# Merging of the pool and delta-net branches: gated pool tiles loaded by plain DMA and added on the Vector engine, gate loads and last-quarter copies rescheduled

A Trainium2 kernel in raw Bass, reviewed for correctness before it was run.

## The reference

~~~python
import jax
import jax.numpy as jnp
from jax import lax
import numpy as np
D_MODEL = 2048
BATCH = 1
SEQ = 512
DEPTH = 1
N_META = 16
POOL_GROUPS = 4
POOL_WINDOWS = (2, 4, 8, 16)
POOL_WIDTH = D_MODEL // 2
POOL_GROUP_DIM = POOL_WIDTH // POOL_GROUPS
DN_HEADS = 16
DN_HEAD_DIM = 128
DN_WIDTH = DN_HEADS * DN_HEAD_DIM
CONV_WIDTH = 4
CHUNK = 64
NORM_EPS = 1e-6
IN_SPLIT_SIZES = (POOL_WIDTH, POOL_WIDTH, DN_WIDTH, DN_WIDTH, DN_WIDTH, DN_WIDTH, DN_HEADS, DN_HEADS, D_MODEL, D_MODEL)
IN_COLS = 2 * POOL_WIDTH + 4 * DN_WIDTH + 2 * DN_HEADS + 2 * D_MODEL
kernel_name = "hybrid_pool_gated_deltanet_block"
def rmsnorm(x, w):
    xf = x.astype(jnp.float32)
    y = xf * lax.rsqrt(jnp.mean(xf * xf, axis=-1, keepdims=True) + NORM_EPS)
    return (y * w.astype(jnp.float32)).astype(x.dtype)
def l2norm(x):
    return x * lax.rsqrt(jnp.sum(x * x, axis=-1, keepdims=True) + NORM_EPS)
def causal_multiscale_pool(u, mix_w, scale):
    Bsz, L, _ = u.shape
    uf = u.astype(jnp.float32)
    csum = jnp.concatenate([jnp.zeros((Bsz, 1, POOL_WIDTH), jnp.float32), jnp.cumsum(uf, axis=1)], axis=1)
    t = jnp.arange(1, L + 1)
    pooled = []
    for gi, w in enumerate(POOL_WINDOWS):
        c = csum[..., gi * POOL_GROUP_DIM:(gi + 1) * POOL_GROUP_DIM]
        lag = jnp.pad(c, ((0, 0), (w, 0), (0, 0)))[:, :L + 1]
        cnt = jnp.minimum(t, w).astype(jnp.float32)[None, :, None]
        pooled.append((c[:, 1:] - lag[:, 1:]) / cnt)
    pooled = jnp.concatenate(pooled, axis=-1) - uf
    pooled = pooled.reshape(Bsz, L, POOL_GROUPS, POOL_GROUP_DIM)
    mixed = jnp.einsum('blgc,gcd->blgd', pooled, mix_w.astype(jnp.float32)).reshape(Bsz, L, POOL_WIDTH)
    return mixed * scale.astype(jnp.float32)
def causal_depthwise_conv_silu(x, w):
    K = w.shape[0]
    L = x.shape[1]
    xp = jnp.pad(x, ((0, 0), (K - 1, 0), (0, 0)))
    y = xp[:, K - 1:K - 1 + L] * w[K - 1]
    for kk in range(K - 1):
        y = y + xp[:, kk:kk + L] * w[kk]
    return jax.nn.silu(y)
def chunk_gated_delta_rule(q, k, v, beta, g):
    Bsz, Lp, H, Dk = q.shape
    Dv = v.shape[-1]
    N = Lp // CHUNK
    def to_chunks(t):
        return jnp.moveaxis(t.reshape((Bsz, N, CHUNK) + t.shape[2:]), 3, 1)
    q, k, v, beta, g = to_chunks(q), to_chunks(k), to_chunks(v), to_chunks(beta), to_chunks(g)
    gcum = jnp.cumsum(g, axis=-1)
    causal = jnp.tril(jnp.ones((CHUNK, CHUNK), bool))
    strict = jnp.tril(jnp.ones((CHUNK, CHUNK), bool), -1)
    diff = gcum[..., :, None] - gcum[..., None, :]
    decay = jnp.where(causal, jnp.exp(jnp.where(causal, diff, 0.0)), 0.0)
    k_beta = k * beta[..., None]
    v_beta = v * beta[..., None]
    lmat = jnp.where(strict, jnp.einsum('bhncd,bhnsd->bhncs', k_beta, k) * decay, 0.0)
    eye = jnp.eye(CHUNK, dtype=jnp.float32)
    tmat = lax.linalg.triangular_solve(eye + lmat, jnp.broadcast_to(eye, lmat.shape), left_side=True, lower=True)
    u_c = jnp.einsum('bhncs,bhnsd->bhncd', tmat, v_beta)
    w_c = jnp.einsum('bhncs,bhnsd->bhncd', tmat, k_beta * jnp.exp(gcum)[..., None])
    qk = jnp.where(causal, jnp.einsum('bhncd,bhnsd->bhncs', q, k) * decay, 0.0)
    q_dec = q * jnp.exp(gcum)[..., None]
    k_dec = k * jnp.exp(gcum[..., -1:] - gcum)[..., None]
    g_last = jnp.exp(gcum[..., -1])
    def step(S, xs):
        u_i, w_i, q_i, k_i, qk_i, gl_i = xs
        v_new = u_i - jnp.einsum('bhcd,bhde->bhce', w_i, S)
        o_i = jnp.einsum('bhcd,bhde->bhce', q_i, S) + jnp.einsum('bhcs,bhse->bhce', qk_i, v_new)
        S = S * gl_i[..., None, None] + jnp.einsum('bhcd,bhce->bhde', k_i, v_new)
        return S, o_i
    xs = tuple(jnp.moveaxis(t, 2, 0) for t in (u_c, w_c, q_dec, k_dec, qk, g_last))
    S0 = jnp.zeros((Bsz, H, Dk, Dv), jnp.float32)
    _, o = lax.scan(step, S0, xs)
    o = jnp.transpose(o, (1, 0, 3, 2, 4))
    return o.reshape(Bsz, Lp, H, Dv)
def gated_deltanet_branch(q, k, v, z, b, a, conv_w, A_log, dt_bias, norm_w):
    Bsz, L, _ = q.shape
    qkv = causal_depthwise_conv_silu(jnp.concatenate([q, k, v], axis=-1), conv_w)
    q, k, v = jnp.split(qkv.astype(jnp.float32), 3, axis=-1)
    heads = lambda t: t.reshape(Bsz, L, DN_HEADS, DN_HEAD_DIM)
    q = l2norm(heads(q)) * (DN_HEAD_DIM ** -0.5)
    k = l2norm(heads(k))
    v = heads(v)
    beta = jax.nn.sigmoid(b.astype(jnp.float32))
    g = -jnp.exp(A_log.astype(jnp.float32)) * jax.nn.softplus(a.astype(jnp.float32) + dt_bias.astype(jnp.float32))
    pad = (-N_META) % CHUNK
    front = lambda t: jnp.pad(t, ((0, 0), (pad, 0)) + ((0, 0),) * (t.ndim - 2))
    o = chunk_gated_delta_rule(front(q), front(k), front(v), front(beta), front(g))[:, pad:]
    o = rmsnorm(o, norm_w) * jax.nn.silu(heads(z.astype(jnp.float32)))
    return o.reshape(Bsz, L, DN_WIDTH)
def hybrid_layer(h, norm_w, w_in, conv_w, A_log, dt_bias, pool_mix, pool_scale, dn_norm_w, w_pool_out, w_dn_out, w_o):
    xn = rmsnorm(h, norm_w)
    proj = xn @ w_in
    splits = np.cumsum(IN_SPLIT_SIZES[:-1]).tolist()
    u_pool, z_pool, q, k, v, z_dn, b, a, gate_pool, gate_dn = jnp.split(proj, splits, axis=-1)
    y_pool = (causal_multiscale_pool(u_pool, pool_mix, pool_scale) * jax.nn.silu(z_pool.astype(jnp.float32))).astype(h.dtype)
    y_dn = gated_deltanet_branch(q, k, v, z_dn, b, a, conv_w, A_log, dt_bias, dn_norm_w).astype(h.dtype)
    merged = jax.nn.sigmoid(gate_pool) * (y_pool @ w_pool_out) + jax.nn.sigmoid(gate_dn) * (y_dn @ w_dn_out)
    return h + merged @ w_o
def setup_inputs(seed: int = 0) -> dict:
    key = jax.random.key(seed)
    ks = jax.random.split(key, 14)
    nrm = jax.random.normal
    x = nrm(ks[0], (BATCH, SEQ, D_MODEL), jnp.float32)
    meta_tokens = nrm(ks[1], (N_META, D_MODEL), jnp.float32)
    norm_w = 1.0 + 0.02 * nrm(ks[2], (DEPTH, D_MODEL), jnp.float32)
    w_in = nrm(ks[3], (DEPTH, D_MODEL, IN_COLS), jnp.float32) * D_MODEL ** -0.5
    conv_w = nrm(ks[4], (DEPTH, CONV_WIDTH, 3 * DN_WIDTH), jnp.float32) * CONV_WIDTH ** -0.5
    A_log = jnp.log(jax.random.uniform(ks[5], (DEPTH, DN_HEADS), jnp.float32, minval=1.0, maxval=16.0))
    dt = jnp.exp(jax.random.uniform(ks[6], (DEPTH, DN_HEADS), jnp.float32, minval=float(np.log(1e-3)), maxval=float(np.log(1e-1))))
    dt_bias = dt + jnp.log(-jnp.expm1(-dt))
    pool_mix = nrm(ks[7], (DEPTH, POOL_GROUPS, POOL_GROUP_DIM, POOL_GROUP_DIM), jnp.float32) * POOL_GROUP_DIM ** -0.5
    pool_scale = 1.0 + 0.02 * nrm(ks[8], (DEPTH, POOL_WIDTH), jnp.float32)
    dn_norm_w = 1.0 + 0.02 * nrm(ks[9], (DEPTH, DN_HEAD_DIM), jnp.float32)
    w_pool_out = nrm(ks[10], (DEPTH, POOL_WIDTH, D_MODEL), jnp.float32) * POOL_WIDTH ** -0.5
    w_dn_out = nrm(ks[11], (DEPTH, DN_WIDTH, D_MODEL), jnp.float32) * DN_WIDTH ** -0.5
    w_o = nrm(ks[12], (DEPTH, D_MODEL, D_MODEL), jnp.float32) * D_MODEL ** -0.5
    final_norm_w = 1.0 + 0.02 * nrm(ks[13], (D_MODEL,), jnp.float32)
    return {"x": x, "meta_tokens": meta_tokens, "norm_w": norm_w, "w_in": w_in, "conv_w": conv_w,
            "A_log": A_log, "dt_bias": dt_bias, "pool_mix": pool_mix, "pool_scale": pool_scale,
            "dn_norm_w": dn_norm_w, "w_pool_out": w_pool_out, "w_dn_out": w_dn_out, "w_o": w_o,
            "final_norm_w": final_norm_w}
def reference(x, meta_tokens, norm_w, w_in, conv_w, A_log, dt_bias, pool_mix, pool_scale, dn_norm_w, w_pool_out, w_dn_out, w_o, final_norm_w):
    Bsz = x.shape[0]
    meta = jnp.broadcast_to(meta_tokens.astype(x.dtype)[None], (Bsz, N_META, D_MODEL))
    h = jnp.concatenate([meta, x], axis=1)
    for i in range(DEPTH):
        h = hybrid_layer(h, norm_w[i], w_in[i], conv_w[i], A_log[i], dt_bias[i], pool_mix[i], pool_scale[i],
                         dn_norm_w[i], w_pool_out[i], w_dn_out[i], w_o[i])
    return rmsnorm(h[:, N_META:], final_norm_w)
_drawn_inputs = setup_inputs
def setup_inputs(seed=0):
    import zlib
    import numpy as np
    out = dict(_drawn_inputs(seed))
    spreads = {}
    factors = {'norm_w': 4.377, 'pool_scale': 8.0, 'dn_norm_w': 8.0, 'final_norm_w': 2.777}
    for name, (base, spread) in spreads.items():
        noise = np.random.default_rng([zlib.crc32(name.encode()), seed]).standard_normal(out[name].shape)
        drawn = base * np.exp(spread * noise) if base else spread * noise
        out[name] = jnp.asarray(drawn.astype(out[name].dtype))
    for name, factor in factors.items():
        out[name] = (out[name] * factor).astype(out[name].dtype)
    return out
~~~

## The kernel before

This version passed the check below.

Parts that the change does not touch are left out, as marked.

~~~python
from contextlib import ExitStack
import concourse.bass as bass
from concourse import mybir
F32 = mybir.dt.float32
F32R = mybir.dt.float32r
ALU = mybir.AluOpType
ACT = mybir.ActivationFunctionType
AX_X = mybir.AxisListType.X
P = 128
D = 2048
SEQ = 512
META = 16
T = SEQ + META
HALF = SEQ // 2
MH = META // 2
TH = HALF + MH
KT = D // P
KH = KT // 2
PW = 1024
GROUPS = 4
GD = PW // GROUPS
WINDOWS = (2, 4, 8, 16)
HEADS = 16
PAIRS = HEADS // 2
HD = 128
DNW = HEADS * HD
TAPS = 4
C = 128
NCH = SEQ // C
SLOTS = 2 * NCH
XC = SLOTS * C
XCM = XC + 2 * META
BS = 16
NB = C // BS
NBLK = SLOTS * NB + 2
BROW = BS * C + BS
LOWC = 64
EPS = 1e-6
NEG = -3.0e4
COL_U, COL_ZP = 0, PW
COL_Q, COL_K, COL_V, COL_Z = 2 * PW, 2 * PW + DNW, 2 * PW + 2 * DNW, 2 * PW + 3 * DNW
COL_BA = 2 * PW + 4 * DNW
COL_GATE = COL_BA + 2 * HEADS
CW = 256
UK = 8
CB = 512
NCB = D // CB
NEXT = 0
ORDER = (7, 6, 2, 5, 4, 3, NEXT)
ORDER_LAST = (7, 6, 2, 5, 4, 3)
ORDER_EARLY = (7, 6, 2, 5, 4, NEXT, 3)
ORDER_ALONE = (NEXT,)
EIGHT_FIRST = ("eight products, its own P1 first",)
EIGHT_SECOND = ("eight products, B22 first",)
EIGHT = ("eight products",)
REST = ((4, 1, "b"), (4, 5, "c"), (5, 1, "b"), (5, 5, "c"), (6, 3, "c"), (6, 2, "b"), (7, 3, "c"), (7, 2, "b"),
# ... lines 57 to 72 left out
AHEAD = 4
RINGS = 5
HK = KH // 2
CP_PAIR0 = 2 * GROUPS
CP_GATE0 = CP_PAIR0 + 4 * PAIRS
NGATE = 2 * D // CW
TABLES_AT = 2
NCP = CP_GATE0 + NGATE
PRE = NCP
DN0 = PRE + 1
END = DN0 + D // CW
RA, RB, RE, RF = range(4)
# ... lines 85 to 109 left out
def finished(b):
    return b - (b > PRE)
def base_of(b):
    return counted(b, "chunk")
ALL_CHUNKS = base_of(NCP)
ALL_SPLITS = counted(NCP, "split")
# ... lines 116 to 129 left out
CI = 0
CUP = CI + P
CEPS = CUP + C
CODD = CEPS + 1
NCONST = CODD + 1
CU, CONES = NCONST, NCONST + P
CSEL = CONES + P
CZERO = CSEL + P
NZERO = -(-NBLK * BROW // P)
NCOLS = CZERO + NZERO
NTILE_CONV = 3 * HEADS
ROW_NORM, ROW_PS, ROW_DN = 2 * NTILE_CONV, 2 * NTILE_CONV + KT, 2 * NTILE_CONV + KT + PW // P
NROW_A, NROW_B = ROW_DN + 1, 2 * NTILE_CONV
BETA, GCUM, NEG_EG, EG, EDEC, GL = range(6)
NKIND = 6
NSLOT = SLOTS + 2
# ... lines 146 to 162 left out
def build(nc, x, meta_tokens, norm_w, w_in, conv_w, A_log, dt_bias, pool_mix, pool_scale, dn_norm_w,
          w_pool_out, w_dn_out, w_o, final_norm_w, consts, out):
    gates_d = nc.dram_tensor("gates_scratch", (2 * D, SEQ), F32, kind="Internal").ap()
    y_d = nc.dram_tensor("branch_scratch", (PW + DNW, SEQ), F32, kind="Internal").ap()
    g_d = nc.dram_tensor("gate_sum_scratch", (PAIRS, NSLOT, C), F32, kind="Internal").ap()
    head_d = nc.dram_tensor("head_scratch", (PAIRS, 8, P, T), F32, kind="Internal").ap()
    gram_d = nc.dram_tensor("gram_scratch", (P, NZERO), F32, kind="Internal").ap()
    pool_d = nc.dram_tensor("pool_out_scratch", (D, SEQ), F32, kind="Internal").ap()
    inv_d = [nc.dram_tensor(f"inverse_scratch{i}", (P, NZERO), F32, kind="Internal").ap() for i in range(2)]
    outer = ExitStack()
    with outer:
        def tensors(stack):
            def sb(name, shape, dt=F32):
                return stack.enter_context(nc.sbuf_tensor(name, shape, dt))
            return sb
        def sem(name):
            return outer.enter_context(nc.semaphore(name))
# ... lines 180 to 190 left out
        XA = KH * TH
        DW = 12288
        X_AT = DW
        RAW_AT = X_AT + 14 * XA
        RING_AT = RAW_AT + 4 * KH * P
        SNAP_AT = RING_AT + RINGS * 2 * HK * P
        class Layout:
            def __init__(self):
                self.stack, self.at = ExitStack(), 0
            def tensor(self, name, shape, dt=F32):
# ... lines 201 to 204 left out
                return self.stack.enter_context(nc.sbuf_tensor(name, [P] + list(shape), dt))
            def skip_to(self, column):
                assert column >= self.at, (column, self.at)
                if column > self.at:
                    self.tensor(f"skip{self.stack_id}_{self.at}", [column - self.at])
            def close(self):
                self.stack.close()
        def layout(number):
            made = Layout()
            made.stack_id = number
# ... lines 215 to 237 left out
        XPLACE = (1, 7, 6, 4, 2, 5, 3)
# ... lines 239 to 315 left out
        lay.skip_to(2 * UK * SEQ)
        yd = lay.tensor("yd", [2, 2, 2, SEQ])
        lay.close()
        unit_raw = [part.rearrange("p s k c -> p (s k c)").rearrange("p (k c) -> p k c", c=CW) for part in (raw[:, 0:2, :, :], raw[:, 2:4, :, :])]
        unit_raw += [uraw[:, :, :]]
        lay = layout(5)
        merged = lay.tensor("merged", [KT, SEQ])
        g1 = lay.tensor("g1", [2, 2, SEQ])
        mh_first = lay.tensor("mh_first", [4, SEQ], F32R)
        lay.close()
        def set_at(product_of):
            return X_AT + 2 * XA * XPLACE.index(product_of)
        lay = layout(7)
        xsum = {}
        for product_of in XPLACE:
            if product_of > 3:
                lay.skip_to(set_at(product_of) + XA)
                xsum[product_of] = lay.tensor(f"xsum{product_of}", [KH, TH])
        lay.close()
        lay = layout(6)
        ml = lay.tensor("ml", [KT, SEQ], F32R)
        mh_last = lay.tensor("mh_last", [4, SEQ], F32R)
        cw_raw, cw_high, cw_low = {}, {}, {}
        for product_of in XPLACE:
            lay.skip_to(set_at(product_of))
# ... lines 341 to 352 left out
        CW_SETS = (6, 2, 5, 4)
# ... lines 354 to 360 left out
        pj = [outer.enter_context(nc.psum_tensor(f"pj{i}", [P, 2, 512], F32)) for i in range(2)]
        pg = [outer.enter_context(nc.psum_tensor(f"pg{i}", [P, 512], F32)) for i in range(3)]
        pt = outer.enter_context(nc.psum_tensor("pt", [P, 512], F32))
# ... lines 364 to 400 left out
        x_mm, x_ready, y_mm, s_ready = sem("x_mm"), sem("x_ready"), sem("y_mm"), sem("s_ready")
        t_mm, t_ready = sem("t_mm"), sem("t_ready")
        ks_mm, qs_mm, r_ready, tr_mm, vn_ready = sem("ks_mm"), sem("qs_mm"), sem("r_ready"), sem("tr_mm"), sem("vn_ready")
        st_mm, st_upd, qkv_mm, o_inter, o_ready = sem("st_mm"), sem("st_upd"), sem("qkv_mm"), sem("o_inter"), sem("o_ready")
        o_ssq, o_var, o_sqrt, o_rstd, o_fac = sem("o_ssq"), sem("o_var"), sem("o_sqrt"), sem("o_rstd"), sem("o_fac")
        o_scaled, o_tr, y_ready, y_stored = sem("o_scaled"), sem("o_tr"), sem("y_ready"), sem("y_stored")
        pe_gate = sem("pe_gate")
        yraw_loaded = sem("yraw_loaded")
        g0_loaded = [sem(f"g0_loaded{i}") for i in range(3)]
        unit_done, unit_stored = sem("unit_done"), sem("unit_stored")
        yd_loaded = [sem("yd_loaded0"), sem("yd_loaded1")]
        g1_loaded = [sem("g1_loaded0"), sem("g1_loaded1")]
        mg_step, mg_done = sem("mg_step"), [sem("mg_done0"), sem("mg_done1")]
        m_hi, m_lo = sem("m_hi"), sem("m_lo")
        w_hi, w_lo, w_used, c_done, res_done = sem("w_hi"), sem("w_lo"), sem("w_used"), sem("c_done"), sem("res_done")
        res_loaded, fnw_loaded, c_ssq = sem("res_loaded"), sem("fnw_loaded"), sem("c_ssq")
        weighed, scaled_low, scaled_high = sem("weighed"), sem("scaled_low"), sem("scaled_high")
        fin_sum, fin_sqrt, fin_rstd, out_stored = sem("fin_sum"), sem("fin_sqrt"), sem("fin_rstd"), sem("out_stored")
        TILE_ROWS = [META] + [P] * 4
        def slot(t, i):
            return t[:, i * C:(i + 1) * C]
        def head(t, h):
            return t[:, h * NCH * C:(h + 1) * NCH * C].rearrange("p (n c) -> p n c", c=C)
        def slots(t):
            return t[:, 0:XC].rearrange("p (i c) -> p i c", c=C)
# ... lines 426 to 435 left out
        NSTEP = 2
        Q0 = W0 + 7
        TOK_ROUNDS = {G0: [("k", i) for i in range(0, 4)], G0 + 1: [("k", i) for i in range(4, 8)],
# ... lines 439 to 441 left out
        TOK_STEPS = sorted(TOK_ROUNDS)
        TOK_COPIES = {m + (V0 <= m < Q0): m for m in TOK_STEPS}
        META_TOK, ALL_TOK = 2 * SLOTS + 4, 3 * SLOTS + 4
# ... lines 445 to 447 left out
        QUARTERS = [slice(32 * b, 32 * b + 32) for b in range(4)]
        PAIRED = [(QUARTERS[0], QUARTERS[1]), (QUARTERS[2], QUARTERS[3])]
# ... lines 450 to 460 left out
        NUNIT = D // P
        SET_SUMS = ((7, "f12", "f22"), (6, "x7", "f11"), (5, "f12", "f11"), (4, "x6", "f21"))
        SET_SPLITS = (1, 2, 3, 7, 6, 5, 4)
        STAGE = len(SET_SUMS) + len(SET_SPLITS)
        STEPS_AT, STEPS = 2, 4
        C_SPLITS = (6, 7, 8, 9)
# ... lines 467 to 469 left out
        Y_HI, Y_LO = 14, 12
        SET_HI, SET_LO, SET_SUM = Y_HI + UK, Y_LO + UK, 8
        C_SPLIT, C_USED, C_LOADED = 2 * NUNIT, NUNIT, (48, 64, 16, 0)
# ... lines 473 to 478 left out
            return yd[:, q % 2, k_half, :, HALF * half:HALF * (half + 1)]
        def set_own(what, q):
            return set_source({1: "f11", 2: "f21", 3: "f22"}.get(what, f"x{what}"), q)
        def set_steps(n):
            first = STEPS * (n - STEPS_AT)
            return [(s // STAGE, s % STAGE) for s in range(first, first + STEPS) if 0 <= s < 4 * STAGE]
        def unit_buffer(n):
            return 2 if n < 2 else n // 2 % 2
        def unit_ring(n):
            return (2, 0)[n % 2]
        def unit_gate(n):
            return (n + 2) % 3
        def m_ready(k):
            return mg_done[k // 2 % 2], 32 * (k // 4 + 1)
        def c0_of(kind):
            return {"u": 0, "k": 0, "v": 0, "q": 4}.get(kind, MH)
        POOL_KINDS, PAIR_KINDS, GATE_KINDS = ("u", "zp"), ("k", "q", "v", "z"), ("gate", "gate")
        PAIR_HOOKS = 28 * len(PAIR_KINDS)
        def delta_step(h):
            return h // 2 if h % 2 == 0 else None
        def table_step(h):
            return next((m for m in range(16) if 7 * m // 4 == h), None)
        def snapped(b, which):
            return counted(b, "snap") + {"s1": 1, "s4": 2, "s2": 3, "half": 2}[which]
        def added(b, which):
            if eight(b):
# ... lines 505 to 543 left out
        def _(sp):
# ... lines 545 to 557 left out
            for slot, quarter in ((RA, 11), (RE, 12), (RB, 21), (RF, 22)):
                load_raw(slot, quarter, COL_U)
            sp.dma_start(wba[:, 0:KT, :], w_in[0, :, COL_BA:COL_GATE].rearrange("(k p) c -> p k c", p=P)).then_inc(ba_loaded, 16)
            sp.dma_start(sums[:, :, :], consts[:, CU:CU + 3 * P].rearrange("p (i c) -> p i c", i=3)).then_inc(ba_loaded, 16)
            sp.dma_start(al[:, 0, :], A_log.broadcast_to([P, HEADS])).then_inc(ba_loaded, 16)
            sp.dma_start(al[:, 1, :], dt_bias.broadcast_to([P, HEADS])).then_inc(ba_loaded, 16)
            def load_kq(d):
                for c in range(2):
                    sp.wait_ge(head_stored[c], 64 * d + 32)
                sp.wait_ge(pe_chunk, base_of(CP_PAIR0 + 4 * d + 3))
                sp.dma_start(kq[:, :, :, :].rearrange("p a h t -> p (a h) t"),
                             head_d[bass.ds(d, 1), 0:4, :, :].rearrange("d a p t -> p (d a) t")).then_inc(kq_loaded, 16)
# ... lines 570 to 647 left out
            load_unit(3)
            sp.wait_ge(x_lo, SET_LO + 3)
            load_stage(2)
            sp.wait_ge(w_lo, 12)
            load_unit(4)
            sp.wait_ge(x_lo, SET_LO + len(SET_SPLITS) + 3)
            load_stage(3)
            for jp in range(5, NUNIT // 2):
                sp.wait_ge(w_lo, 4 * jp - 4)
                load_unit(jp)
            for units, pieces in ((NUNIT - 2, ((RA, 11), (buffer_of(DN0, DN0 % 2, 7), 21))),
                                  (NUNIT, ((RF, 22), (buffer_of(DN0, DN0 % 2, 2), 12)))):
                sp.wait_ge(w_lo, 2 * units)
                for slot, quarter in pieces:
                    load_raw(slot, quarter, 0, w_dn_out)
            for b in range(DN0, END - 1):
                block_loads(b, b % 2, (b + 1 - DN0) * CW, None, w_dn_out)
            def load_c(u):
                if u < 4:
                    sp.wait_ge(pe_chunk, base_of(END - 1) + 2 * (u // 2))
                else:
                    sp.wait_ge(w_lo, C_SPLIT + 4 * (u - 4) + 4)
                blk, part = u // 4, u % 4
                sp.dma_start(rawc[u % 4],
                             w_o[0, part * 4 * P:(part + 1) * 4 * P, blk * CB:(blk + 1) * CB].rearrange("(k p) c -> p k c", p=P)
                             ).then_inc(w_loaded[u % 4], 16)
            for u in range(4):
                load_c(u)
            sp.wait_ge(pe_chunk, base_of(END))
            x_rows = x[0].rearrange("(n p) d -> p n d", p=P)
            for i in range(2):
                sp.dma_start(res[:, :, i * 1024:(i + 1) * 1024], x_rows[:, :, i * 1024:(i + 1) * 1024]).then_inc(res_loaded, 16)
            sp.wait_ge(add_done, counted(END, "add"))
            sp.dma_start(fnw[:, :], final_norm_w.unsqueeze(0).broadcast_to([P, D])).then_inc(fnw_loaded, 16)
            for u in range(4, 4 * NCB):
                load_c(u)
            for n in range(4):
                sp.wait_ge(scaled_low, n + 1)
                sp.dma_start(out[0, n * P:(n + 1) * P, 0:1024], res[:, n, 0:1024]).then_inc(out_stored, 16)
                sp.wait_ge(scaled_high, 2 * n + 2)
                sp.dma_start(out[0, n * P:(n + 1) * P, 1024:D], res[:, n, 1024:D]).then_inc(out_stored, 16)
            sp.wait_ge(out_stored, 16 * 8)
        @block.tensor
        def _(pe):
            def product(dst, lhs, rhs, start, stop):
                return pe.matmul(dst, lhs, rhs, start=start, stop=stop)
            def eight_products(b, par, kind, kind_next, hook):
# ... lines 695 to 700 left out
                for chunk, (at_split, factor, bank) in enumerate(plan):
# ... lines 702 to 713 left out
                    if is_first(b) and chunk < 8:
                        if factor == 1:
                            pe.wait_ge(x_lo_pool, 1 + half)
                        else:
                            pe.wait_ge(x_lo, {3: 1, 2: 3, 5: 5}[factor] + half)
                    pe.wait_ge(lo_done, splits(b) + at_split + 1)
                    for k in range(HK):
# ... lines 721 to 725 left out
                        if k == HK - 1:
                            mm.then_inc(pe_chunk, 1)
                        if k % 2 == 1:
                            hook(2 * chunk + k // 2)
            def block_products(b, par, kind, kind_next, hook):
# ... lines 731 to 734 left out
                for i, what in enumerate(order):
# ... lines 736 to 752 left out
                    for h in range(2):
                        chunk = 2 * i + h
                        slot = ring_slot(b, chunk)
                        if b == 2 and what in (7, 6, 4):
                            pe.wait_ge(x_lo, {7: 7, 6: 9, 4: 11}[what] + h)
                        pe.wait_ge(lo_done, splits(b) + chunk + 1)
                        for k in range(HK):
# ... lines 760 to 764 left out
                            if k == HK - 1:
                                mm.then_inc(pe_chunk, 1)
                            if k % 2 == 1:
                                hook(2 * chunk + k // 2)
# ... lines 769 to 1003 left out
            pe.wait_ge(y_ready, 2 * PAIRS)
            pe.wait_ge(x_lo, Y_LO + UK)
            unit_banks = [pg[0], pg[1], pg[2], pt]
            for n in range(NUNIT):
# ... lines 1008 to 1017 left out
            def tile_terms(blk, kt, n):
# ... lines 1019 to 1021 left out
                return mm
            pe.wait_ge(unit_done, NUNIT)
            for blk in range(NCB - 1):
                if blk == 1:
                    pe.wait_ge(add_done, counted(END, "add"))
                    pe.wait_ge(last_done, finished(END))
                if blk > 1:
                    pe.wait_ge(res_done, 4 * (blk - 1))
                for kt in range(KT):
                    if blk == 0:
                        pe.wait_ge(m_lo, kt + 1)
                    pe.wait_ge(w_lo, C_SPLIT + KT * blk + kt + 1)
                    for n in range(4):
                        mm = tile_terms(blk, kt, n)
# ... lines 1036 to 1044 left out
        def _(act):
# ... lines 1046 to 1140 left out
            def x_hi_part(what, half, source):
                rows = slice(HK * half, HK * (half + 1))
                copy(xh[what][:, rows, :], source[:, rows, :]).then_inc(x_hi, 1)
            act.wait_ge(x_rstd, 5)
            act.activation(xt[4], xt[4], ACT.Copy, scale=stat[:, 2, 4:5]).then_inc(x_scaled_last, 1)
# ... lines 1146 to 1159 left out
            x_hi_part(5, 0, fd)
            act.wait_ge(pe_chunk, 2)
            copy(snap[:, 0, :], bank_a[0][:, 0:TH]).then_inc(snap_done, 1)
            act.wait_ge(x_sum, 2)
# ... lines 1164 to 1194 left out
            def pool_blocks(g):
                for z in range(2):
                    b = 2 * g + z
                    def event(t, z=z, b=b):
                        if g == 0:
                            x_his(b, t)
                        if b == 0 and t == 8:
                            act.wait_ge(x_lo, 6)
                            last_to_time(0, 0, "u", ub[:, 0, :])
                        if z == 0 and t == 0 and g > 0:
# ... lines 1205 to 1239 left out
            def delta(d, m):
# ... lines 1241 to 1245 left out
                if m in TOK_COPIES:
# ... lines 1247 to 1249 left out
                    if TOK_ROUNDS[own][0] == ("v", 0):
                        wait(norm_sqrt, 1, 1)
                        wait(mq_ready, 3, 3)
                    wait(tok_tr, len(TOK_STEPS), TOK_STEPS.index(own) + 1)
                    for i, (what, at) in enumerate(TOK_ROUNDS[own]):
                        src = pt[:, i * P:(i + 1) * P]
# ... lines 1256 to 1395 left out
            def gate_store(i, c):
                act.wait_ge(gate_sig, 2 * i + 2 - c)
                act.dma_start(gates_d[bass.ds((2 * i + c) * P, P), :], stg[:, c, 0:SEQ]).then_inc(gate_stored[c], 16)
            def gate_tail(b, par, t):
                if t == 0:
# ... lines 1401 to 1433 left out
            def unit_split(n, half):
                if half == 0:
# ... lines 1436 to 1439 left out
                    else:
                        act.wait_ge(pe_chunk, ALL_CHUNKS - 3 if n == 0 else ALL_CHUNKS)
                own = unit_raw[unit_buffer(n)][:, HK * half:HK * (half + 1), P * (n % 2):P * (n % 2 + 1)]
                copy(wh[:, unit_ring(n) + half, :, :], own).then_inc(w_hi, 1)
            def set_split(q, i):
# ... lines 1445 to 1447 left out
                if what > 3:
                    act.wait_ge(x_sum, SET_SUM + len(SET_SUMS) * q + 1 + [made for made, one, two in SET_SUMS].index(what))
                copy(set_rows(xh[what], q), set_own(what, q)).then_inc(x_hi, 1)
            def into_units(t):
# ... lines 1452 to 1467 left out
                        set_split(q, step - len(SET_SUMS))
            for at in range(3):
                split_hi(DN0, DN0 % 2, at)
            def split_c(blk, kt):
                if kt % 4 == 0:
                    act.wait_ge(w_loaded[kt // 4], C_LOADED[kt // 4] + 16 * blk + 16)
                if blk > 0:
                    act.wait_ge(w_used, C_USED + KT * (blk - 1) + kt + 1)
                else:
                    act.wait_ge(pe_chunk, base_of(END - 1) + after(ORDER_LAST, CW_SETS[kt // 4]))
                copy(cwh[kt], rawc[kt // 4][:, kt % 4, :]).then_inc(w_hi, 1)
            def m_split(k):
                act.wait_ge(*m_ready(k))
                if 4 <= k < 12:
                    act.wait_ge(pe_chunk, base_of(END))
                copy(mhs[k], merged[:, k, :]).then_inc(m_hi, 1)
            for b in range(DN0, END):
                def branch(t, b=b):
                    j = b - DN0
                    if t == 0 and j > 0:
                        last_to_time(b - 1, 1 - b % 2, "gate", merged[:, 2 * j - 2, :])
                    if t in (4, 6) and j in (4, 5):
                        m_split(2 * (j - 4) + t // 2 - 2)
                    if b == END - 1 and t in C_SPLITS:
                        split_c(0, C_SPLITS.index(t))
                block_acts(b, b % 2, "gate", "gate", branch, no_hook)
            last_to_time(END - 1, (END - 1) % 2, "gate", merged[:, KT - 2, :])
            def squares(blk, n):
                act.wait_ge(res_done, 4 * blk + n + 1)
                act.activation(cbanks[blk % 2][n], res[:, n, blk * CB:(blk + 1) * CB], ACT.Square,
                               accum_out=ssp[:, n, blk:blk + 1]).then_inc(c_ssq, 1)
            for kt in range(4, KT):
                split_c(0, kt)
                m_split(kt)
            for blk in range(1, NCB):
# ... lines 1503 to 1516 left out
        def _(dve):
            tt = dve.tensor_tensor
            def split_lo(of, par, at):
# ... lines 1520 to 1522 left out
                if (of, at) == (PRE, 1):
                    dve.wait_ge(unit_stored, 16 * NUNIT - 32)
                tt(wl[:, slot, :, :], raw[:, buffer_of(of, par, what), HK * half:HK * (half + 1), :], wh[:, slot, :, :].bitcast(F32),
                   ALU.subtract).then_inc(lo_done, 1)
# ... lines 1527 to 1547 left out
            def c21(b, kind, dst):
                order = order_of(b)
                dve.wait_ge(snap_done, snapped(b, "s2"))
                dve.wait_ge(pe_chunk, base_of(b) + max(after(order, 4), after(order, 6)))
                for part, cols in placed(kind, 0, dst):
                    ins = tt(part, bank_b[:, cols], snap[:, 2, cols], ALU.subtract)
                ins.then_inc(add_done, 1)
            def c22(b, par, kind, dst):
                dve.wait_ge(snap_done, snapped(b, "s4"))
                dve.wait_ge(pe_chunk, base_of(b) + after(order_of(b), 5))
                for part, cols in placed(kind, 1, dst):
                    ins = tt(part, snap[:, 3, cols], bank_a[par][:, cols], ALU.subtract)
                ins.then_inc(add_done, 1)
            def c11(b, par, kind, dst):
                dve.wait_ge(snap_done, snapped(b, "s1"))
                dve.wait_ge(pe_chunk, base_of(b) + after(order_of(b), 2))
                for part, cols in placed(kind, 0, dst):
                    ins = tt(part, snap[:, par, cols], bank_c[:, cols], ALU.add)
                ins.then_inc(add_done, 1)
            def eight_steps(b, par, kind, dst, free, event, hook, early):
# ... lines 1568 to 1572 left out
                for t in range(chunks(b)):
                    early(t)
                    if t == 14 + late:
                        free(1)
                        dve.wait_ge(snap_done, snapped(b, "half"))
                        dve.wait_ge(pe_chunk, base_of(b) + 13 + late)
                        half_sum(snap[:, 3], bank_c, 1, dst[1])
                        dve.wait_ge(pe_chunk, base_of(b) + 14 + late)
                        for part, cols in placed(kind, 0, dst[1]):
                            ins = dve.tensor_copy(part, bank_b[:, cols])
# ... lines 1583 to 1589 left out
                    if t == 8 + late:
                        free(0)
                        dve.wait_ge(snap_done, snapped(b, "s1"))
                        dve.wait_ge(pe_chunk, base_of(b) + 6 + late)
                        half_sum(snap[:, par], bank_a[1 - par], 1, dst[0])
                    event(t)
# ... lines 1596 to 1643 left out
            def x_total(dst, one, two, op, half):
                rows = slice(HK * half, HK * (half + 1))
                tt(dst[:, rows, :], one[:, rows, :], two[:, rows, :], op).then_inc(x_sum, 1)
            def x_lo_part(what, half, source, high):
                rows = slice(HK * half, HK * (half + 1))
                dve.wait_ge(x_hi, high)
                tt(xl[what][:, rows, :], source[:, rows, :], xh[what][:, rows, :].bitcast(F32), ALU.subtract).then_inc(x_lo, 1)
            for i in range(5):
                r = TILE_ROWS[i]
# ... lines 1653 to 1682 left out
            def x_sums(b, t):
# ... lines 1684 to 1692 left out
                if b == 1 and t in (2, 3):
                    dve.wait_ge(x_sum, 5 + t - 2)
                    dve.wait_ge(x_lo, 3 + t - 2)
                    x_total(f21, f11, f21, ALU.add, t - 2)
                if b == 1 and t in (5, 6):
# ... lines 1698 to 1700 left out
            def ba_split():
                dve.wait_ge(ba_loaded, 64)
                tt(wba[:, KT:3 * KH, :], wba[:, 0:KH, :], wba[:, KH:KT, :], ALU.add).then_inc(ba_sum, 1)
                dve.wait_ge(ba_zero, 1)
                def parity(t, e, low):
# ... lines 1706 to 1997 left out
            def y_low(b, t):
                if y_part(b, t) is not None:
                    k = y_part(b, t)
                    dve.wait_ge(x_hi, Y_HI + k + 1)
                    tt(yl[:, k, :], yraw[:, k, :], yh[:, k, :].bitcast(F32), ALU.subtract).then_inc(x_lo, 1)
            for i in range(2, NGATE // 2 - 1):
                for k in range(2):
# ... lines 2005 to 2011 left out
            def unit_weighed(n):
                dve.wait_ge(g0_loaded[unit_gate(n)], 16 * (n // 3) + 16)
                dve.wait_ge(w_used, n + 1)
                gate = g0[unit_gate(n)]
                tt(gate, gate, (pg[0], pg[1], pg[2], pt)[n % 4][:, :], ALU.mult).then_inc(unit_done, 1)
            def set_step(q, step):
                if step < len(SET_SUMS):
                    what, one, two = SET_SUMS[step]
                    if step == 0:
                        dve.wait_ge(yd_loaded[q % 2], 32 * (q // 2) + 32)
                    if one[0] == "x":
                        dve.wait_ge(x_sum, SET_SUM + len(SET_SUMS) * q + step)
                    op = ALU.add if what == 4 else ALU.subtract
                    if what == 4:
                        dve.wait_ge(x_sum, SET_SUM + len(SET_SUMS) * q + 2)
                    tt(set_own(what, q), set_source(one, q), set_source(two, q), op).then_inc(x_sum, 1)
                else:
                    i = step - len(SET_SUMS)
                    what = SET_SPLITS[i]
                    dve.wait_ge(x_hi, SET_HI + len(SET_SPLITS) * q + i + 1)
                    tt(set_rows(xl[what], q), set_own(what, q), set_rows(xh[what], q).bitcast(F32), ALU.subtract).then_inc(x_lo, 1)
            def into_units(t):
                if t == 10:
                    for half in range(2):
                        unit_low(0, half)
            gate_block(NCP - 1, 1, into_units, no_hook)
            dve.wait_ge(pe_chunk, ALL_CHUNKS)
            for n in range(NUNIT):
                if n < NUNIT - 1:
# ... lines 2041 to 2055 left out
            split_lo(DN0, DN0 % 2, 2)
            def weighed_by_gate(j, c):
                if c == 1:
                    dve.wait_ge(g1_loaded[j % 2], 32 * (j // 2) + 32)
                    dve.wait_ge(add_done, added(DN0 + j, "second"))
                else:
                    dve.wait_ge(add_done, added(DN0 + j, "C11"))
                    dve.wait_ge(last_done, finished(DN0 + j) + 1)
                tile = merged[:, 2 * j + c, :]
                tt(tile, tile, g1[:, j % 2, c, :], ALU.mult).then_inc(mg_step, 1)
            def split_c(blk, kt):
                dve.wait_ge(w_hi, C_SPLIT + KT * blk + kt + 1)
                tt(cwl[kt], rawc[kt // 4][:, kt % 4, :], cwh[kt].bitcast(F32), ALU.subtract).then_inc(w_lo, 1)
            def m_low(k):
                dve.wait_ge(m_hi, k + 1)
                tt(ml[:, k, :], merged[:, k, :], mhs[k].bitcast(F32), ALU.subtract).then_inc(m_lo, 1)
            def no_wait(c):
                return None
            for b in range(DN0, END):
                def branch(t, b=b):
                    j = b - DN0
                    if t == 1 and j > 0:
                        weighed_by_gate(j - 1, 0)
                    if t == 10:
                        weighed_by_gate(j, 1)
                    if t in (4, 6) and j in (4, 5):
                        m_low(2 * (j - 4) + t // 2 - 2)
                    if b == END - 1 and t in C_SPLITS:
                        split_c(0, C_SPLITS.index(t))
                block_steps(b, b % 2, "gate", [merged[:, 2 * (b - DN0) + c, :] for c in range(2)], no_wait, branch, no_hook)
            weighed_by_gate(END - 1 - DN0, 0)
            def residual(blk, n):
                if blk < NCB - 1:
                    dve.wait_ge(w_used, C_USED + KT * (blk + 1))
                else:
                    dve.wait_ge(c_done, n + 1)
                dve.wait_ge(res_loaded, 32)
                part = res[:, n, blk * CB:(blk + 1) * CB]
                tt(part, part, cbanks[blk % 2][n], ALU.add).then_inc(res_done, 1)
            def weigh(blk, n):
                dve.wait_ge(c_ssq, 4 * blk + n + 1)
                dve.wait_ge(fnw_loaded, 16)
                cols = slice(blk * CB, (blk + 1) * CB)
                tt(res[:, n, cols], res[:, n, cols], fnw[:, cols], ALU.mult).then_inc(weighed, 1)
            for kt in range(4, KT):
                split_c(0, kt)
                m_low(kt)
            for blk in range(1, NCB):
                for kt in range(KT):
                    split_c(blk, kt)
                for n in range(4):
                    residual(blk - 1, n)
                for n in range(4):
                    weigh(blk - 1, n)
            last = slice((NCB - 1) * CB, D)
            for n in range(4):
                residual(NCB - 1, n)
                dve.wait_ge(c_ssq, 4 * (NCB - 1) + n + 1)
                dve.tensor_reduce(fin[:, 0, n:n + 1], ssp[:, n, :], AX_X, ALU.add).then_inc(fin_sum, 1)
# ... lines 2115 to 2123 left out
        def _(pool):
# ... lines 2125 to 2137 left out
            mix_load(0)
            pool.wait_ge(x_lo, 12)
            pool.memset(wb[:, :, :].bitcast(F32), 0.0).then_inc(ba_zero, 1)
            for i in range(2):
# ... lines 2142 to 2156 left out
            def row_addition(d):
                pool.wait_ge(guard_loaded, 32 * d + 32)
                pool.dma_start(dec[:, 0:XC], g_d[d:d + 1, 0:SLOTS, :].rearrange("a i c -> a (i c)").broadcast_to([P, XC]),
                               accum_op=ALU.add).then_inc(rowg_loaded, 16)
                pool.dma_start(tail(dec), g_d[d:d + 1, SLOTS:, 0:META].broadcast_to([META, 2, META]),
                               accum_op=ALU.add).then_inc(rowg_loaded, 16)
            def blocks_out(d):
                pool.wait_ge(mk_ready, d + 1)
# ... lines 2165 to 2180 left out
            def head_out(d):
                pool.wait_ge(y_ready, 2 * d + 2)
                pool.dma_start(y_d[PW + CW * d:PW + CW * (d + 1), :].rearrange("(h e) t -> e h t", e=P), zst).then_inc(y_stored, 16)
            branch_store(GROUPS - 1)
            pool.wait_ge(yp_stored, 16 * GROUPS)
# ... lines 2186 to 2188 left out
            pool.wait_ge(tab_dve, 6)
            guard_load(0)
            row_addition(0)
            for d in range(PAIRS):
                blocks_out(d)
                inverses_back(d)
                if d < PAIRS - 1:
                    guard_load(d + 1)
                    row_addition(d + 1)
                head_out(d)
            def gate_load(n):
                pool.dma_start(g0[unit_gate(n)], gates_d[n * P:(n + 1) * P, :]).then_inc(g0_loaded[unit_gate(n)], 16)
            def second_gates(j):
                for c in range(2):
                    pool.dma_start(g1[:, j % 2, c, :], gates_d[D + j * CW + c * P:D + j * CW + (c + 1) * P, :]).then_inc(g1_loaded[j % 2], 16)
            pool.wait_ge(pe_chunk, ALL_CHUNKS)
            pool.wait_ge(add_done, counted(NCP, "add"))
            for c in range(2):
                pool.wait_ge(gate_stored[c], 16 * NGATE)
            for n in range(3):
                gate_load(n)
            for n in range(NUNIT):
                pool.wait_ge(unit_done, n + 1)
                pool.dma_start(pool_d[n * P:(n + 1) * P, :], g0[unit_gate(n)]).then_inc(unit_stored, 16)
                pool.wait_ge(unit_stored, 16 * n + 16)
                if n + 3 < NUNIT:
                    gate_load(n + 3)
            pool.wait_ge(x_lo, SET_LO + 3 * len(SET_SPLITS))
            for j in range(2):
                second_gates(j)
            for j in range(D // CW):
                for step, c in enumerate((1, 0)):
                    pool.wait_ge(mg_step, 2 * j + step + 1)
                    if step == 0 and j > 1:
                        pool.wait_ge(mg_done[j % 2], 32 * (j // 2))
                    rows = slice(j * CW + c * P, j * CW + (c + 1) * P)
                    pool.dma_start(merged[:, 2 * j + c, :], pool_d[rows, :], accum_op=ALU.add).then_inc(mg_done[j % 2], 16)
                if j + 2 < D // CW:
                    second_gates(j + 2)
_INS = ["x", "meta_tokens", "norm_w", "w_in", "conv_w", "A_log", "dt_bias", "pool_mix", "pool_scale", "dn_norm_w",
        "w_pool_out", "w_dn_out", "w_o", "final_norm_w"]
def kernel(**inputs):
    import numpy as np
    import concourse.bacc as bacc
    from concourse.bass_utils import run_bass_kernel_spmd
    nc = bacc.Bacc("TRN2", target_bir_lowering=False, num_devices=1)
    arrays = {f"in_{n}": np.ascontiguousarray(inputs[n]) for n in _INS}
    arrays["in_consts"] = constants()
    args = [nc.dram_tensor(n, a.shape, mybir.dt.from_np(a.dtype), kind="ExternalInput").ap() for n, a in arrays.items()]
    out = nc.dram_tensor("out", (1, SEQ, D), F32, kind="ExternalOutput").ap()
    build(nc, *args, out)
    return run_bass_kernel_spmd(nc, [arrays], core_ids=[0]).results[0]["out"]
~~~

## The change

The accumulating DMAs that added the stored pool product to `merged` are replaced by four plain loads of four tiles each into `gated`, followed by a Vector add in `m_whole`. The load buffers reuse columns that the high parts of `merged` take over later, so each tile can be split almost in place. The second-branch gate loads move from the Pool queue to the ACT queue. The last quarter of each block but the last is copied and weighed inside its own block at steps 12 and 13, and the first four tiles are split during blocks 2 to 5.

~~~diff
--- before.py
+++ after.py
@@ -324,8 +324,16 @@
         mh_first = lay.tensor("mh_first", [4, SEQ], F32R)
         lay.close()
         def set_at(product_of):
             return X_AT + 2 * XA * XPLACE.index(product_of)
+        lay = layout(8)
+        lay.skip_to(KT * SEQ)
+        gated_last = lay.tensor("gated_last", [4, SEQ])
+        gated_first = lay.tensor("gated_first", [4, SEQ])
+        lay.skip_to(set_at(3))
+        gated_set = lay.tensor("gated_set", [2, 4, SEQ])
+        lay.close()
+        gated = [gated_first[:, :, :], gated_set[:, 0, :, :], gated_set[:, 1, :, :], gated_last[:, :, :]]
         lay = layout(7)
         xsum = {}
         for product_of in XPLACE:
             if product_of > 3:
@@ -409,9 +417,10 @@
         g0_loaded = [sem(f"g0_loaded{i}") for i in range(3)]
         unit_done, unit_stored = sem("unit_done"), sem("unit_stored")
         yd_loaded = [sem("yd_loaded0"), sem("yd_loaded1")]
         g1_loaded = [sem("g1_loaded0"), sem("g1_loaded1")]
-        mg_step, mg_done = sem("mg_step"), [sem("mg_done0"), sem("mg_done1")]
+        mg_step, mg_done = sem("mg_step"), sem("mg_done")
+        gated_loaded = [sem("gated_loaded0"), sem("gated_loaded1")]
         m_hi, m_lo = sem("m_hi"), sem("m_lo")
         w_hi, w_lo, w_used, c_done, res_done = sem("w_hi"), sem("w_lo"), sem("w_used"), sem("c_done"), sem("res_done")
         res_loaded, fnw_loaded, c_ssq = sem("res_loaded"), sem("fnw_loaded"), sem("c_ssq")
         weighed, scaled_low, scaled_high = sem("weighed"), sem("scaled_low"), sem("scaled_high")
@@ -487,10 +496,10 @@
         def unit_ring(n):
             return (2, 0)[n % 2]
         def unit_gate(n):
             return (n + 2) % 3
-        def m_ready(k):
-            return mg_done[k // 2 % 2], 32 * (k // 4 + 1)
+        def m_step(j, t):
+            return j - 2 if t == 5 and 2 <= j < 6 else None
         def c0_of(kind):
             return {"u": 0, "k": 0, "v": 0, "q": 4}.get(kind, MH)
         POOL_KINDS, PAIR_KINDS, GATE_KINDS = ("u", "zp"), ("k", "q", "v", "z"), ("gate", "gate")
         PAIR_HOOKS = 28 * len(PAIR_KINDS)
@@ -659,8 +668,14 @@
                                   (NUNIT, ((RF, 22), (buffer_of(DN0, DN0 % 2, 2), 12)))):
                 sp.wait_ge(w_lo, 2 * units)
                 for slot, quarter in pieces:
                     load_raw(slot, quarter, 0, w_dn_out)
+            def load_gated(i):
+                rows = pool_d[4 * P * i:4 * P * (i + 1), :].rearrange("(k p) t -> p k t", p=P)
+                sp.dma_start(gated[i], rows).then_inc(gated_loaded[i % 2], 16)
+            sp.wait_ge(x_lo, SET_LO + 4 * len(SET_SPLITS))
+            sp.wait_ge(unit_stored, 16 * NUNIT)
+            load_gated(0)
             for b in range(DN0, END - 1):
                 block_loads(b, b % 2, (b + 1 - DN0) * CW, None, w_dn_out)
             def load_c(u):
                 if u < 4:
@@ -673,8 +688,12 @@
                              ).then_inc(w_loaded[u % 4], 16)
             for u in range(4):
                 load_c(u)
             sp.wait_ge(pe_chunk, base_of(END))
+            for i in range(1, 3):
+                load_gated(i)
+            sp.wait_ge(mg_step, KT)
+            load_gated(3)
             x_rows = x[0].rearrange("(n p) d -> p n d", p=P)
             for i in range(2):
                 sp.dma_start(res[:, :, i * 1024:(i + 1) * 1024], x_rows[:, :, i * 1024:(i + 1) * 1024]).then_inc(res_loaded, 16)
             sp.wait_ge(add_done, counted(END, "add"))
@@ -1476,19 +1495,28 @@
                 else:
                     act.wait_ge(pe_chunk, base_of(END - 1) + after(ORDER_LAST, CW_SETS[kt // 4]))
                 copy(cwh[kt], rawc[kt // 4][:, kt % 4, :]).then_inc(w_hi, 1)
             def m_split(k):
-                act.wait_ge(*m_ready(k))
-                if 4 <= k < 12:
-                    act.wait_ge(pe_chunk, base_of(END))
+                act.wait_ge(mg_done, k + 1)
                 copy(mhs[k], merged[:, k, :]).then_inc(m_hi, 1)
+            def second_gates(j):
+                if j > 1:
+                    act.wait_ge(mg_step, 2 * j - 2)
+                else:
+                    act.wait_ge(x_lo, SET_LO + 3 * len(SET_SPLITS))
+                for c in range(2):
+                    act.dma_start(g1[:, j % 2, c, :], gates_d[D + j * CW + c * P:D + j * CW + (c + 1) * P, :]).then_inc(g1_loaded[j % 2], 16)
+            for j in range(2):
+                second_gates(j)
             for b in range(DN0, END):
                 def branch(t, b=b):
                     j = b - DN0
-                    if t == 0 and j > 0:
-                        last_to_time(b - 1, 1 - b % 2, "gate", merged[:, 2 * j - 2, :])
-                    if t in (4, 6) and j in (4, 5):
-                        m_split(2 * (j - 4) + t // 2 - 2)
+                    if t == 12:
+                        last_to_time(b, b % 2, "gate", merged[:, 2 * j, :])
+                    if t == 10 and 0 < j < END - 1 - DN0:
+                        second_gates(j + 1)
+                    if m_step(j, t) is not None:
+                        m_split(m_step(j, t))
                     if b == END - 1 and t in C_SPLITS:
                         split_c(0, C_SPLITS.index(t))
                 block_acts(b, b % 2, "gate", "gate", branch, no_hook)
             last_to_time(END - 1, (END - 1) % 2, "gate", merged[:, KT - 2, :])
@@ -2065,22 +2093,27 @@
                 tt(tile, tile, g1[:, j % 2, c, :], ALU.mult).then_inc(mg_step, 1)
             def split_c(blk, kt):
                 dve.wait_ge(w_hi, C_SPLIT + KT * blk + kt + 1)
                 tt(cwl[kt], rawc[kt // 4][:, kt % 4, :], cwh[kt].bitcast(F32), ALU.subtract).then_inc(w_lo, 1)
+            def m_whole(k):
+                dve.wait_ge(gated_loaded[k // 4 % 2], 16 * (k // 8) + 16)
+                dve.wait_ge(mg_step, 2 * (k // 2) + (1 if k % 2 == 1 else 2))
+                tt(merged[:, k, :], merged[:, k, :], gated[k // 4][:, k % 4, :], ALU.add).then_inc(mg_done, 1)
             def m_low(k):
                 dve.wait_ge(m_hi, k + 1)
                 tt(ml[:, k, :], merged[:, k, :], mhs[k].bitcast(F32), ALU.subtract).then_inc(m_lo, 1)
             def no_wait(c):
                 return None
             for b in range(DN0, END):
                 def branch(t, b=b):
                     j = b - DN0
-                    if t == 1 and j > 0:
-                        weighed_by_gate(j - 1, 0)
+                    if t == 13:
+                        weighed_by_gate(j, 0)
                     if t == 10:
                         weighed_by_gate(j, 1)
-                    if t in (4, 6) and j in (4, 5):
-                        m_low(2 * (j - 4) + t // 2 - 2)
+                    if m_step(j, t) is not None:
+                        m_whole(m_step(j, t))
+                        m_low(m_step(j, t))
                     if b == END - 1 and t in C_SPLITS:
                         split_c(0, C_SPLITS.index(t))
                 block_steps(b, b % 2, "gate", [merged[:, 2 * (b - DN0) + c, :] for c in range(2)], no_wait, branch, no_hook)
             weighed_by_gate(END - 1 - DN0, 0)
@@ -2098,8 +2131,9 @@
                 cols = slice(blk * CB, (blk + 1) * CB)
                 tt(res[:, n, cols], res[:, n, cols], fnw[:, cols], ALU.mult).then_inc(weighed, 1)
             for kt in range(4, KT):
                 split_c(0, kt)
+                m_whole(kt)
                 m_low(kt)
             for blk in range(1, NCB):
                 for kt in range(KT):
                     split_c(blk, kt)
@@ -2197,11 +2231,8 @@
                     row_addition(d + 1)
                 head_out(d)
             def gate_load(n):
                 pool.dma_start(g0[unit_gate(n)], gates_d[n * P:(n + 1) * P, :]).then_inc(g0_loaded[unit_gate(n)], 16)
-            def second_gates(j):
-                for c in range(2):
-                    pool.dma_start(g1[:, j % 2, c, :], gates_d[D + j * CW + c * P:D + j * CW + (c + 1) * P, :]).then_inc(g1_loaded[j % 2], 16)
             pool.wait_ge(pe_chunk, ALL_CHUNKS)
             pool.wait_ge(add_done, counted(NCP, "add"))
             for c in range(2):
                 pool.wait_ge(gate_stored[c], 16 * NGATE)
@@ -2212,20 +2243,8 @@
                 pool.dma_start(pool_d[n * P:(n + 1) * P, :], g0[unit_gate(n)]).then_inc(unit_stored, 16)
                 pool.wait_ge(unit_stored, 16 * n + 16)
                 if n + 3 < NUNIT:
                     gate_load(n + 3)
-            pool.wait_ge(x_lo, SET_LO + 3 * len(SET_SPLITS))
-            for j in range(2):
-                second_gates(j)
-            for j in range(D // CW):
-                for step, c in enumerate((1, 0)):
-                    pool.wait_ge(mg_step, 2 * j + step + 1)
-                    if step == 0 and j > 1:
-                        pool.wait_ge(mg_done[j % 2], 32 * (j // 2))
-                    rows = slice(j * CW + c * P, j * CW + (c + 1) * P)
-                    pool.dma_start(merged[:, 2 * j + c, :], pool_d[rows, :], accum_op=ALU.add).then_inc(mg_done[j % 2], 16)
-                if j + 2 < D // CW:
-                    second_gates(j + 2)
 _INS = ["x", "meta_tokens", "norm_w", "w_in", "conv_w", "A_log", "dt_bias", "pool_mix", "pool_scale", "dn_norm_w",
         "w_pool_out", "w_dn_out", "w_o", "final_norm_w"]
 def kernel(**inputs):
     import numpy as np
~~~

## The check

The check is the build for the chip, then a run in the instruction-level simulator with its race detector on. The run must end, and the outputs must be finite and agree with the reference within bounds. The ways it can end:

A. it passes
B. a data race: two accesses to the same memory (SBUF, PSUM or DRAM) that nothing orders, a PSUM bank conflict among them
C. a semaphore race: a wait that different increments can meet, or an increment or clear that is not ordered with a wait and can change what the wait sees
D. deadlock or hang: instructions wait on each other for ever, whether the build finds the cycle, the simulator stops, or the run times out
E. NaN or inf turns up in an output or on the way
F. wrong values: finite, but they differ from the reference by more than the check allows
G. a read of memory that was never written or still holds another tile's data, or an access out of bounds
H. the build refuses the kernel: no space, an operand or instruction that the hardware rules do not allow, or a check of the builder such as low-precision accumulation
I. the chip stops the program with an error

## The review, before the run

**`gated_loaded`, the new DMA semaphores (highest risk).** `load_gated(i)` adds 16 to `gated_loaded[i % 2]`. Loads 0 and 2 share one semaphore, and loads 1 and 3 share the other. `m_whole(k)` waits for `gated_loaded[k // 4 % 2], 16 * (k // 8) + 16`. That is 16 on semaphore 0 for k=0..3, 16 on semaphore 1 for k=4..7, and 32 on each for the rest. The totals are right.

The order within each pair differs:

- Loads 0 and 2: load 2 is issued after `sp.wait_ge(pe_chunk, base_of(END))`. Reaching that count needs DVE splits from blocks after j=2, and DVE ran `m_whole(0)` at j=2, t=5, having waited for 16. Load 0 has therefore landed before load 2 is issued.
- Loads 1 and 3: load 1 is issued after `base_of(END)`. The only wait before load 3 is `sp.wait_ge(mg_step, KT)`. The sixteenth `mg_step` comes from `weighed_by_gate(END - 1 - DN0, 0)`, which stands in DVE's program before the loop holding `m_whole(4)`. It depends on ACT's last copy and on `g1`, and never on load 1.

Both DMAs can thus be in flight on `gated_loaded[1]` while DVE waits for 16. Increments of load 3 can help meet the wait meant for load 1, so `m_whole(4)` could read `gated_set` too soon. The Trainium skill's page "DMA: Bandwidth & Descriptors" says engines post their shares independently and that one queue does not order completions. It asks for one semaphore per in-flight transfer.

The removed code guarded this case on its own queue with `pool.wait_ge(mg_done[j % 2], 32 * (j // 2))`. Its target tiles were distinct, so that wait served only the semaphore. The new sequence has no counterpart. A wait by SP for 16 on `gated_loaded[1]`, or a third semaphore, would close it.

**Aliased buffers.** `gated_first` (10240..12288) lies on `mh_first` and on the odd half of `yd`. Load 0 waits for `SET_LO + 4 * len(SET_SPLITS)` = 48, after the last odd-stage read. `gated_last` (8192..10240) lies on `g1` and `mh_last`, and `mg_step` 16 covers every `g1` read. `gated_set` takes 4096 of the 4224 columns of set 3, and `base_of(END)` covers its last product.

ACT overwrites `mhs[k]` only after `mg_done` reaches k+1, which is safe if tile k has the same columns in both layouts. The set-3 part of `mhs` is not shown, so this is a smaller doubt.

**`g1` on ACT.** `second_gates(j)` waits for `mg_step` 2j-2, which is every weighing through j-2. Calls at j=1..6 issue 2..7, and the first two are issued before the loop. Counts of 32 per trip match `32 * (j // 2) + 32`. The `gates_d` stores are ordered through Pool's `gate_stored` waits, `g0_loaded`, DVE, and then `x_lo` 41 (step 32, unit 10).

**Last-quarter copies.** A full block has 14 chunks and product 3 ends at chunk 12, so t=12 fits. The last block has 12 chunks, so t=12 and t=13 never occur there. The retained calls after the loops handle it once. The weighing order, and with it `mg_step`, is unchanged.

**Deadlock.** At t=5 DVE adds and then waits for `m_hi`, while ACT waits for `mg_done` and then copies, so there is no cycle. In the tail, `split_c`, `m_whole` and `m_low` pair with ACT's order. SP's wait for `unit_stored` 256 needs nothing from the later `block_loads`. `mg_step` 16 needs only weights already loaded.

**`mg_done`.** It now has one producer, DVE, with k in order from 0 to 15. Safe.

**Numerics and shapes.** The same fp32 sum is formed. The rows `4 * P * i` with `(k p) t -> p k t` match tile 4i+k.

The place that deserves the least trust is the pair `load_gated(1)` and `load_gated(3)` on `gated_loaded[1]`.

Chances: A 0.14, B 0.07, C 0.70, D 0.04, E 0.00, F 0.02, G 0.02, H 0.01, I 0.00.

Forecast: C

## The result

The version failed with a semaphore race.

~~~text
SemaphoreRace: DVE (I-26960) waits for semaphore $238 gated_loaded1 >= 16, which can be met by SP (I-759) (incremented it to 16) and also by SP (I-762) (incremented it to 32): on hardware the wait may pass after either.
~~~

## The repair

A later version passed the same check. Against the failing version:

~~~diff
--- before.py
+++ after.py
@@ -685,25 +685,26 @@
                 blk, part = u // 4, u % 4
                 sp.dma_start(rawc[u % 4],
                              w_o[0, part * 4 * P:(part + 1) * 4 * P, blk * CB:(blk + 1) * CB].rearrange("(k p) c -> p k c", p=P)
                              ).then_inc(w_loaded[u % 4], 16)
             for u in range(4):
                 load_c(u)
             sp.wait_ge(pe_chunk, base_of(END))
             for i in range(1, 3):
                 load_gated(i)
-            sp.wait_ge(mg_step, KT)
-            load_gated(3)
             x_rows = x[0].rearrange("(n p) d -> p n d", p=P)
             for i in range(2):
                 sp.dma_start(res[:, :, i * 1024:(i + 1) * 1024], x_rows[:, :, i * 1024:(i + 1) * 1024]).then_inc(res_loaded, 16)
             sp.wait_ge(add_done, counted(END, "add"))
             sp.dma_start(fnw[:, :], final_norm_w.unsqueeze(0).broadcast_to([P, D])).then_inc(fnw_loaded, 16)
+            sp.wait_ge(mg_step, KT)
+            sp.wait_ge(mg_done, 8)
+            load_gated(3)
             for u in range(4, 4 * NCB):
                 load_c(u)
             for n in range(4):
                 sp.wait_ge(scaled_low, n + 1)
                 sp.dma_start(out[0, n * P:(n + 1) * P, 0:1024], res[:, n, 0:1024]).then_inc(out_stored, 16)
                 sp.wait_ge(scaled_high, 2 * n + 2)
                 sp.dma_start(out[0, n * P:(n + 1) * P, 1024:D], res[:, n, 1024:D]).then_inc(out_stored, 16)
             sp.wait_ge(out_stored, 16 * 8)
         @block.tensor
~~~

## Which parts matter

Each of these was run through the same check:

- only the part of the repair at lines 694 to 695 (from `sp.wait_ge(mg_step, KT)`) of the failing version: deadlocked ("DeadlockException: Deadlock detected! / simulate(): machine quiescent with 12 timeline(s) still parked — deadlock: /   core 0 I-16339: parked on SemWait { wait: SyncWait { sync_type: semaphore, id: 240, ant_name: Some("m_lo"), wait_mode: sem_ge_imm, wait_value: Some(13), wait_reg: None }, receive_overhead_ns: 12 }")
- only the part of the repair at lines 701 to 701 (from `for u in range(4, 4 * NCB):`) of the failing version: failed with a semaphore race, as before

## Why

**The fault.** `load_gated(i)` ends in `.then_inc(gated_loaded[i % 2], 16)`, so loads 1 and 3 raise the same semaphore. In the failing version SP runs these lines in sequence:

- `for i in range(1, 3):` / `load_gated(i)`
- `sp.wait_ge(mg_step, KT)`
- `load_gated(3)`

The consumer is `m_whole(k)` on DVE, which waits for `gated_loaded[k // 4 % 2], 16 * (k // 8) + 16`. For k=4 to 7 that is semaphore 1 at 16. For k=12 to 15 it is semaphore 1 at 32.

The only wait between loads 1 and 3 is for `mg_step` to reach 16. The sixteenth increment comes from `weighed_by_gate(END - 1 - DN0, 0)`. DVE runs that call before `for kt in range(4, KT):`, the loop that holds `m_whole(4)` to `m_whole(7)`. So `mg_step` can reach 16 before DVE has waited on load 1 at all, and nothing in that chain needs load 1 to have landed.

SP is then free to issue load 3 while load 1 may still be in flight. The tool names the two increments: one brings `gated_loaded1` to 16, the other to 32. By those values they are loads 1 and 3. A DVE wait for 16 can pass after either. The message does not say which of the four waits for 16 was reported.

**What removes it.** The repair moves `load_gated(3)` down and puts `sp.wait_ge(mg_done, 8)` before it. `mg_done` is raised only by `m_whole`, in the order k=0 to 15, so its eighth increment comes from `m_whole(7)`. By then all four DVE waits for 16 have passed, load 1 has landed and its tiles have been read. Load 3 can no longer count towards any of those waits. This is a cure in the kernel's ordering, not a silencing of the check.

**The runs of parts.**

- Only the added lines: the early `load_gated(3)` stays, and the race is reported as before.
- Only the deletion: load 3 is never issued. In PE's code `pe.wait_ge(m_lo, kt + 1)` asks for 13 at kt=12. The thirteenth `m_lo` comes from `m_low(12)`, which follows `m_whole(12)` in DVE's loop `for kt in range(4, KT):`. `m_whole(12)` waits for 32 on `gated_loaded[1]`, and load 1 alone gives 16. So the waiter on `m_lo` waits for DVE, and DVE waits for a load that no line issues. That fits the printed park on `m_lo` at 13.

The two parts are therefore one move and belong together.

**What has nothing to do with the race.** The kept `sp.wait_ge(mg_step, KT)` guards `gated_last`, which lies on `g1`. DVE's program order already puts the sixteenth `mg_step` before the eighth `mg_done`. The `res` and `fnw` loads are unchanged and only come earlier relative to load 3. Loads 0 and 2 share `gated_loaded[0]` in the same way. They were left alone in the version that passed. `m_whole(0)` to `m_whole(3)` run during blocks j=2 to 5, before `base_of(END)` can be reached, and load 2 is issued after that count.

**Not settled.**

- No run separates the new wait from the new position. `sp.wait_ge(mg_done, 8)` at the old place was not run.
- `sp.wait_ge(gated_loaded[1], 16)` before load 3 was not run either. The version before the change passed with a wait of that form, `pool.wait_ge(mg_done[j % 2], 32 * (j // 2))`. That makes it plausible, but does not prove it.

## On a chip

It could do harm on a chip: `m_whole(4)` might add parts of `gated_set` that load 1 has not yet written and give wrong numbers with no error. This rests on the Trainium skill's page "DMA: Bandwidth & Descriptors", which says that the up to 16 engines of a DMA finish independently and reports stale partitions on trn2 when two DMAs in flight shared one semaphore. How often it would happen here is not shown: one engine would have to finish its share of load 3 before another has finished its share of load 1.

## The review in hindsight

The review was right in letter, semaphore and pair. The step that decided it was asking what the sixteenth `mg_step` depends on: "It depends on ACT's last copy and on `g1`, and never on load 1." It placed that increment before the loop with `m_whole(4)` in DVE's own order, so the wait on SP could not stand in for a wait on load 1. It also cleared loads 0 and 2 by the same kind of test, and the repaired version passed with that pair untouched.

It proposed "A wait by SP for 16 on `gated_loaded[1]`, or a third semaphore, would close it." The repair waits instead for the consumer through `mg_done`. The first of the two proposals follows the wait form of the passing version; neither was run.

## What to carry to other kernels

When several DMAs take turns on one semaphore, list for each threshold every increment that could help reach it. Then find the line that holds back the next DMA until the earlier count has arrived or been consumed. A wait placed there for another reason, such as freeing a reused buffer, may not order the semaphore: trace what its last increment depends on. When a change replaces a DMA stream, look at the waits it deletes, since one of them may have kept the counts apart.
